# A change to a kernel

A Trainium2 kernel in Tile for eight cores. Each change is traced through the code before it is run; then its result is given, and at the end why.

## The inputs

From the reference program:

~~~python
D_MODEL = 1024
BATCH = 1
SEQ = 1024
DEPTH = 1
GRID_W = 64
N_ATT_HEADS = 8
ATT_HEAD_DIM = 64
D_ATT = N_ATT_HEADS * ATT_HEAD_DIM
WIN_H_MAX = 8
WIN_W = 16
Q_BLOCK_W = 16
KV_BLOCK_W = Q_BLOCK_W + WIN_W
N_COL_BLOCKS = GRID_W // Q_BLOCK_W
D_REC = D_MODEL
N_REC_BLOCKS = 16
REC_BLOCK = D_REC // N_REC_BLOCKS
CONV_W = 4
LRU_C = 8.0
N_DIR = 2
D_FF = 4 * D_MODEL
EPS = 1e-6
D_IN = 3 * D_ATT + 2 * D_REC + 2 * D_MODEL
SPLITS = [int(v) for v in np.cumsum([D_ATT, D_ATT, D_ATT, D_REC, D_REC, D_MODEL])]
kernel_name = "hybrid_natten_rglru_gated_encoder"
_drawn_inputs = setup_float32
def setup_float32(seed: int = 0) -> dict:
    key = jax.random.key(0)
    ks = jax.random.split(key, 20)
    f32 = jnp.float32
    nrm = lambda k, shape, fan_in: jax.random.normal(k, shape, f32) * (fan_in ** -0.5)
    x = jax.random.normal(ks[0], (BATCH, SEQ, D_MODEL), f32)
    ln1_g = 1.0 + 0.05 * jax.random.normal(ks[1], (DEPTH, D_MODEL), f32)
    w_in = nrm(ks[2], (DEPTH, D_MODEL, D_IN), D_MODEL)
    b_in = 0.02 * jax.random.normal(ks[3], (DEPTH, D_IN), f32)
    rpb = 0.02 * jax.random.normal(ks[4], (DEPTH, N_ATT_HEADS, 2 * WIN_H_MAX - 1, 2 * WIN_W - 1), f32)
    w_att_o = nrm(ks[5], (DEPTH, D_ATT, D_MODEL), D_ATT)
    conv_w = nrm(ks[6], (DEPTH, CONV_W, D_REC), CONV_W)
    conv_b = 0.02 * jax.random.normal(ks[7], (DEPTH, D_REC), f32)
    w_rg_a = nrm(ks[8], (DEPTH, N_DIR, N_REC_BLOCKS, REC_BLOCK, REC_BLOCK), REC_BLOCK)
    b_rg_a = 0.02 * jax.random.normal(ks[9], (DEPTH, N_DIR, D_REC), f32)
    w_rg_i = nrm(ks[10], (DEPTH, N_DIR, N_REC_BLOCKS, REC_BLOCK, REC_BLOCK), REC_BLOCK)
    b_rg_i = 0.02 * jax.random.normal(ks[11], (DEPTH, N_DIR, D_REC), f32)
    a_c = jax.random.uniform(ks[12], (DEPTH, N_DIR, D_REC), f32, 0.9, 0.999)
    a0 = a_c ** (1.0 / LRU_C)
    lru_lambda = jnp.log(a0) - jnp.log1p(-a0)
    w_rec_o = nrm(ks[13], (DEPTH, D_REC, D_MODEL), D_REC)
    w_out = nrm(ks[14], (DEPTH, D_MODEL, D_MODEL), D_MODEL)
    ln2_g = 1.0 + 0.05 * jax.random.normal(ks[15], (DEPTH, D_MODEL), f32)
    w_ff1 = nrm(ks[16], (DEPTH, D_MODEL, D_FF), D_MODEL)
    w_ff2 = nrm(ks[17], (DEPTH, D_FF, D_MODEL), D_FF)
    lnf_g = 1.0 + 0.05 * jax.random.normal(ks[18], (D_MODEL,), f32)
    return {"x": x, "ln1_g": ln1_g, "w_in": w_in, "b_in": b_in, "rpb": rpb,
            "w_att_o": w_att_o, "conv_w": conv_w, "conv_b": conv_b,
            "w_rg_a": w_rg_a, "b_rg_a": b_rg_a, "w_rg_i": w_rg_i, "b_rg_i": b_rg_i,
            "lru_lambda": lru_lambda, "w_rec_o": w_rec_o, "w_out": w_out,
            "ln2_g": ln2_g, "w_ff1": w_ff1, "w_ff2": w_ff2, "lnf_g": lnf_g}
def setup_float32(seed=0):
    import zlib
    import numpy as np
    out = dict(_drawn_inputs(seed))
    spreads = {}
    factors = {'rpb': 37.053, 'b_rg_a': 34.065, 'b_rg_i': 25.203}
    for name, (base, spread) in spreads.items():
        noise = np.random.default_rng([zlib.crc32(name.encode()), seed]).standard_normal(out[name].shape)
        drawn = base * np.exp(spread * noise) if base else spread * noise
        out[name] = __import__('jax').numpy.asarray(drawn.astype(out[name].dtype))
    for name, factor in factors.items():
        out[name] = (out[name] * factor).astype(out[name].dtype)
    return out
def setup_inputs():
    return {k: jnp.asarray(v).astype(jnp.bfloat16) for k, v in setup_float32(0).items()}
~~~

## The kernel

This version passes the check below. Lines that stand in the diff are not repeated here, as marked.

~~~python
import concourse.bass as bass
from concourse import mybir
from concourse.masks import make_identity
BF = mybir.dt.bfloat16
F32 = mybir.dt.float32
AF = mybir.ActivationFunctionType
OP = mybir.AluOpType
AX = mybir.AxisListType
C8 = ("core_a", "core_b", "hbm")
EPS = 1e-6
NEG = -1e30
def input_shard_spec():
    return {
        "x": (None, C8, None),
        "rpb": (None, C8, None, None),
        "conv_w": (None, None, C8),
        "conv_b": (None, C8),
        "w_rg_a": (None, None, C8, None, None),
        "b_rg_a": (None, None, C8),
        "w_rg_i": (None, None, C8, None, None),
        "b_rg_i": (None, None, C8),
        "lru_lambda": (None, None, C8),
    }
def kernel(tc, ins, outs):
# ... lines 25 to 34 stand in the diff
        psum = es.enter_context(tc.psum_pool(name="psum", bufs=8))
        dram = es.enter_context(tc.tile_pool(name="dram", bufs=1, space=bass.MemoryType.DRAM))
        ph1 = tc.sbuf_pool(name="ph1", bufs=1)
# ... lines 38 to 99 stand in the diff
            return bass.AP(tensor=tap.tensor, offset=tap.offset + off, ap=dims)
        def rpap(off, dims):
            return bass.AP(tensor=rp.tensor, offset=rp.offset + off, ap=dims)
        CS, NS = 1920, 480
        for n in (1, 2):
            nc.scalar.dma_start(out=tbap(n * NS, [[CS + 1, 16], [32, 15], [1, 16]]),
                                in_=rpap(7, [[0, 16], [31, 15], [1, 16]]))
        nc.scalar.dma_start(out=tbap(0, [[32, 15], [CS, 8], [1, 16]]),
                            in_=rpap(15, [[31, 15], [-1, 8], [1, 16]]))
        nc.scalar.dma_start(out=tbap(8 * CS, [[CS + 1, 8], [32, 15], [1, 16]]),
                            in_=rpap(7, [[0, 8], [31, 15], [1, 16]]))
        nc.scalar.dma_start(out=tbap(3 * NS + 8, [[CS + 1, 8], [32, 15], [1, 16]]),
# ... lines 112 to 207 stand in the diff
                j, kk = divmod(k, 2)
# ... lines 209 to 216 stand in the diff
                T.matmul(vk[:, 0:256].rearrange("p (g d) -> p g d", g=4), sel[:, n, par, :],
# ... lines 218 to 390 stand in the diff
        nc.sync.dma_start(out=outs[0][0].rearrange("(k p) c -> p k c", p=128), in_=allo[:])
~~~

## The check

Each version is built for the chip and then run in the instruction-level simulator with its race detector on. The run must end, and the outputs must be finite and agree with the reference within bounds. A version can fail by a data race, a semaphore race, a deadlock, NaN or inf, wrong values, a read of memory that it has not written, or a refusal by the build. The simulator fills memory that was never written with NaN and refuses most reads of bytes that still belong to an earlier tile. Tile gives a tile its slot at its first write; tiles of one tag take their slots in the order in which the code first writes them, while other ready work may be reordered; a deadlock over slots is found when the kernel is built.

## Change 1, to the kernel above

~~~diff
--- before.py
+++ after.py
@@ -25,10 +25,10 @@
     nc = tc.nc
     G = [list(range(8))]
     V, S, T, P = nc.vector, nc.scalar, nc.tensor, nc.gpsimd
-    pid = nc.sync.partition_id()
     import contextlib
     es = contextlib.ExitStack()
     with es:
+        es.enter_context(tc.manual_schedule())
         wp = es.enter_context(tc.sbuf_pool(name="wp", bufs=1))
         wm = es.enter_context(tc.sbuf_pool(name="wm", bufs=1))
         keep = es.enter_context(tc.sbuf_pool(name="keep", bufs=1))
@@ -38,62 +38,121 @@
         p1 = ph1.__enter__()
         def bank(name):
             return psum.tile([128, 512], F32, tag="bank", name=name)
-        hT = [p1.tile([128, 8, 256], BF, name=f"hT{j}") for j in range(4)]
+        def after(inst, other):
+            tc.add_manual_dep(inst.ins, other.ins.name,
+                              mybir.DependencyInfo(mybir.DependencyClass.Sync, mybir.DependencyReason.DATA),
+                              reason="weight load pacing")
         attR = keep.tile([64, 8, 128], BF, name="attR")
         recR = keep.tile([128, 8, 128], BF, name="recR")
         gaR = keep.tile([128, 8, 128], BF, name="gaR")
         grR = keep.tile([128, 8, 128], BF, name="grR")
         xs = keep.tile([128, 1024], BF, name="xs")
+        ident = keep.tile([128, 128], BF, name="ident")
+        ident2 = keep.tile([128, 128], BF, name="ident2")
+        cols = keep.tile([128, 48], F32, name="cols")
+        halfc = keep.tile([128, 48], F32, name="halfc")
+        ssq = keep.tile([128, 8], F32, name="ssq")
+        epst = keep.tile([128, 1], F32, name="epst")
+        quart = keep.tile([128, 1], F32, name="quart")
+        bq8 = keep.tile([128, 1], F32, name="bq8")
+        sp = keep.tile([128, 4, 2], F32, name="sp")
+        n4 = keep.tile([128, 2], F32, name="n4")
+        n8 = keep.tile([128, 2], F32, name="n8")
+        sm = keep.tile([128, 8, 4], F32, name="sm")
+        fin = keep.tile([128, 8], F32, name="fin")
+        rows1 = p1.tile([8, 128], BF, name="rows1")
+        rows = p1.tile([48, 128], BF, name="rows")
+        diagr = p1.tile([128, 128], BF, name="diagr")
+        junk = p1.tile([128, 1024], BF, name="junk")
+        zero = p1.tile([128, 512], BF, name="zero")
+        hown = p1.tile([128, 8, 128], BF, name="hown")
+        diag = p1.tile([128, 4, 128], BF, name="diag")
+        wg = p1.tile([128, 4, 128], BF, name="wg")
+        sel = p1.tile([128, 4, 2, 128], BF, name="sel")
+        wqk = p1.tile([128, 8, 2, 64], BF, name="wqk")
+        wv = p1.tile([128, 8, 64], BF, name="wv")
+        vnat = p1.tile([128, 8, 64], BF, name="vnat")
+        upad = p1.tile([128, 1028], BF, name="upad")
+        bias = [p1.tile([128, 4, 384], BF, name=f"bias{h}") for h in range(2)]
+        qT = p1.tile([64, 1024], BF, name="qT")
+        kT = p1.tile([64, 1024], BF, name="kT")
+        vsb = p1.tile([128, 4, 4, 64], BF, name="vsb")
+        prs = [p1.tile([128, 384], BF, name=f"pr{i}") for i in range(4)]
+        pTs = [p1.tile([128, 3, 128], BF, name=f"pT{i}") for i in range(4)]
+        attT = p1.tile([64, 1024], BF, name="attT")
+        ta = [p1.tile([128, 1024], F32, name=f"ta{d}") for d in range(2)]
+        ti = [p1.tile([128, 1024], BF, name=f"ti{d}") for d in range(2)]
+        a2 = [p1.tile([128, 1024], F32, name=f"a2{d}") for d in range(2)]
+        wu = p1.tile([128, 1024], F32, name="wu")
+        uc = p1.tile([128, 1024], BF, name="uc")
+        gy = p1.tile([128, 1024], BF, name="gy")
+        rec = p1.tile([128, 1024], BF, name="rec")
+        wi = [p1.tile([128, 8, 128], BF, name=f"wi{s}") for s in range(4)]
+        hT = [p1.tile([128, 8, 256], BF, name=f"hT{j}") for j in range(4)]
+        gt = [junk, p1.tile([128, 1024], BF, name="gt1")]
+        watt = wm.tile([128, 4, 1024], BF, name="watt", offset=0)
+        wrec = wm.tile([128, 8, 1024], BF, name="wrec", offset=8192)
+        wout = wm.tile([128, 8, 1024], BF, name="wout", offset=24576)
+        w1 = [wp.tile([128, 8, 512], BF, name=f"w1_{m}") for m in range(8)]
+        tb = dram.tile([16, 4, 15, 32], BF, name="tb")
         nc.sync.dma_start(out=xs[:], in_=ins["x"][0])
+        nc.sync.dma_start(out=rows1[:], in_=ins["ln1_g"][0].rearrange("(a c) -> a c", c=128))
+        pid = nc.sync.partition_id()
         w_in = ins["w_in"][0].rearrange("(k p) c -> p k c", p=128)
         w_big = w_in[:, :, 1536:5632].rearrange("p k (s c) -> p k s c", s=4)
         w_qkv = w_in[:, :, 0:1536].rearrange("p k (s c) -> p k s c", s=3)
-        wi = [p1.tile([128, 8, 128], BF, name=f"wi{s}") for s in range(4)]
-        wqk = p1.tile([128, 8, 2, 64], BF, name="wqk")
-        wv = p1.tile([128, 8, 64], BF, name="wv")
-        rows = p1.tile([48, 128], BF, name="rows")
+        b_in = ins["b_in"]
+        bqkv = b_in[:, 0:1536].rearrange("o (s c) -> o s c", s=3)
+        def ldwi(s):
+            return nc.sync.dma_start(out=wi[s][:], in_=w_big[:, :, s, bass.ds(pid * 128, 128)])
+        ldwi(0)
+        for s in range(2):
+            nc.sync.dma_start(out=wqk[:, :, s, :], in_=w_qkv[:, :, s, bass.ds(pid * 64, 64)])
+        V.memset(epst[:], EPS)
+        V.memset(zero[:], 0.0)
+        V.memset(bias[0][:], NEG)
         V.memset(rows[:], 0.0)
-        b_in = ins["b_in"]
-        nc.scalar.dma_start(out=rows[16:24, :], in_=ins["ln1_g"][0].rearrange("(a c) -> a c", c=128))
-        nc.scalar.dma_start(out=rows[24:32, :], in_=ins["ln2_g"][0].rearrange("(a c) -> a c", c=128))
-        nc.scalar.dma_start(out=rows[5:9, :], in_=ins["conv_w"][0])
-        nc.scalar.dma_start(out=rows[9:10, :], in_=ins["conv_b"][:])
-        nc.scalar.dma_start(out=rows[10:12, :], in_=ins["b_rg_a"][0])
-        nc.scalar.dma_start(out=rows[12:14, :], in_=ins["b_rg_i"][0])
-        nc.scalar.dma_start(out=rows[14:16, :], in_=ins["lru_lambda"][0])
-        bqkv = b_in[:, 0:1536].rearrange("o (s c) -> o s c", s=3)
+        make_identity(nc, ident[:])
+        S.activation(fin[:, 0:1], epst[:], AF.Sqrt)
+        tbf = tb[:].rearrange("a b c d -> a (b c d)")
+        nc.scalar.dma_start(out=tbf[:, 0:1536], in_=bias[0][0:16].rearrange("p n k -> p (n k)"))
+        nc.scalar.dma_start(out=tbf[:, 1536:1920], in_=bias[0][0:16, 0])
         nc.sync.dma_start(out=rows[1:5, :], in_=b_in[0, 1536:5632].rearrange("(s c) -> s c", s=4)[:, bass.ds(pid * 128, 128)])
         nc.sync.dma_start(out=rows[0:1, :].rearrange("o (s c) -> o s c", s=2), in_=bqkv[:, 0:2, bass.ds(pid * 64, 64)])
         nc.sync.dma_start(out=rows[32:33, 0:64], in_=bqkv[:, 2, bass.ds(pid * 64, 64)])
-        nc.sync.dma_start(out=wi[0][:], in_=w_big[:, :, 0, bass.ds(pid * 128, 128)])
-        for s in range(2):
-            nc.sync.dma_start(out=wqk[:, :, s, :], in_=w_qkv[:, :, s, bass.ds(pid * 64, 64)])
-        nc.sync.dma_start(out=wv[:], in_=w_qkv[:, :, 2, bass.ds(pid * 64, 64)])
-        for s in range(1, 4):
-            nc.sync.dma_start(out=wi[s][:], in_=w_big[:, :, s, bass.ds(pid * 128, 128)])
-        wg = p1.tile([128, 4, 128], BF, name="wg")
-        P.memset(wg[:], 0.0)
-        for b in range(2):
-            for gi, nm in enumerate(("w_rg_a", "w_rg_i")):
-                nc.scalar.dma_start(
-                    out=wg[b * 64:(b + 1) * 64, 2 * gi:2 * gi + 2, b * 64:(b + 1) * 64],
-                    in_=ins[nm][0][:, b].rearrange("d c e -> c d e"),
-                )
-        ident = keep.tile([128, 128], BF, name="ident")
-        make_identity(nc, ident[:])
-        sel = p1.tile([128, 4, 2, 128], BF, name="sel")
-        P.memset(sel[:], 0.0)
-        for n, c0 in enumerate((0, 8, 24, 32)):
-            for par in range(2):
-                P.tensor_copy(sel[:, n, par, par * 64:(par + 1) * 64].rearrange("p (r c) -> p r c", r=2),
-                              ident[:].rearrange("p (r c) -> p r c", r=2)[:, :, c0:c0 + 32])
-        bias = [p1.tile([128, 4, 384], BF, name=f"bias{h}") for h in range(2)]
-        for h in range(2):
-            P.memset(bias[h][:], NEG)
-        tb = dram.tile([16, 4, 15, 32], BF, name="tb")
-        tbf = tb[:].rearrange("a b c d -> a (b c d)")
-        nc.scalar.dma_start(out=tbf[:, 0:1536], in_=bias[0][0:16].rearrange("p n k -> p (n k)"))
-        nc.scalar.dma_start(out=tbf[:, 1536:1920], in_=bias[0][0:16, 0])
+        nc.gpsimd.dma_start(out=rows[24:32, :], in_=ins["ln2_g"][0].rearrange("(a c) -> a c", c=128))
+        nc.gpsimd.dma_start(out=rows[5:9, :], in_=ins["conv_w"][0])
+        nc.gpsimd.dma_start(out=rows[9:10, :], in_=ins["conv_b"][:])
+        nc.gpsimd.dma_start(out=rows[10:12, :], in_=ins["b_rg_a"][0])
+        wb = bank("warm")
+        for _ in range(7):
+            T.matmul(wb[:], zero[:, 0:128], zero[:], start=True, stop=True)
+        S.activation(junk[:], xs[:], AF.Square, accum_out=ssq[:, 0:1])
+        S.activation(ssq[:, 1:2], ssq[:, 0:1], AF.Sqrt, scale=1.0 / 1024, bias=epst[:])
+        pst1 = psum.tile([128, 8], BF, tag="bank", name="pst1")
+        T.transpose(pst1[:], rows1[:], ident[0:8, 0:8])
+        V.tensor_copy(cols[:, 16:24], pst1[:])
+        V.memset(bias[1][:], NEG)
+        V.reciprocal(ssq[:, 2:3], ssq[:, 1:2])
+        V.tensor_scalar(diagr[:], ident[:], ssq[:, 2:3], None, OP.mult)
+        ccm = tc.collective(
+            replica_groups=G, sems=8,
+            shared_outs=[t[:] for t in hT] + [attR[:], recR[:], gaR[:], grR[:]])
+        cc = ccm.__enter__()
+        for j in range(4):
+            ph = psum.tile([128, 2, 128], F32, tag="bank", name=f"ph{j}")
+            for kk in range(2):
+                T.matmul(ph[:, kk, :], xs[:, (2 * j + kk) * 128:(2 * j + kk + 1) * 128], diagr[:], start=True, stop=True)
+            V.tensor_tensor(hown[:, 2 * j:2 * j + 2, :], ph[:],
+                            cols[:, 16 + 2 * j:18 + 2 * j].unsqueeze(2).broadcast_to([128, 2, 128]), OP.mult)
+            inc = cc.remote_dma_broadcast_einops(
+                hT[j][:], hown[:, 2 * j:2 * j + 2, :].rearrange("p k f -> p (k f)"),
+                remote_sem=cc.sems[j], repeat="R p f -> S p R f")
+        wb2 = bank("warm2")
+        for _ in range(5):
+            T.matmul(wb2[:], zero[:, 0:128], zero[:], start=True, stop=True)
+        nc.gpsimd.dma_start(out=rows[12:14, :], in_=ins["b_rg_i"][0])
+        nc.gpsimd.dma_start(out=rows[14:16, :], in_=ins["lru_lambda"][0])
         tap = tb[:]
         rp = ins["rpb"][0, 0]
         def tbap(off, dims):
@@ -112,96 +171,95 @@
                             in_=rpap(7, [[0, 8], [31, 15], [1, 16]]))
         nc.scalar.dma_start(out=tbap(8 * CS + 3 * NS + 16, [[32, 15], [CS, 8], [1, 16]]),
                             in_=rpap(7, [[31, 15], [-1, 8], [1, 16]]))
-        for h in range(2):
-            for rl in range(8):
-                R = 8 * h + rl
-                rs = min(max(R - 4, 0), 8)
-                k0, d0 = rs - 4 * h, rs - R + 7
+        P.memset(wg[:], 0.0)
+        for b in range(2):
+            for gi, nm in enumerate(("w_rg_a", "w_rg_i")):
                 nc.scalar.dma_start(
-                    out=bias[h][rl * 16:(rl + 1) * 16, :, k0 * 32:(k0 + 8) * 32],
-                    in_=tap[:, :, d0:d0 + 8, :].rearrange("c n d k -> c n (d k)"),
+                    out=wg[b * 64:(b + 1) * 64, 2 * gi:2 * gi + 2, b * 64:(b + 1) * 64],
+                    in_=ins[nm][0][:, b].rearrange("d c e -> c d e"),
                 )
+        def bload(h, b0, nb, k0, d0):
+            dst = bias[h][b0 * 16:(b0 + nb) * 16, :, k0 * 32:(k0 + 8) * 32]
+            if nb == 1:
+                nc.scalar.dma_start(out=dst, in_=tap[:, :, d0:d0 + 8, :].rearrange("c n d k -> c n (d k)"))
+            else:
+                nc.scalar.dma_start(out=dst.rearrange("(r c) n k -> r c n k", c=16),
+                                    in_=tbap(d0 * 32, [[32, nb], [CS, 16], [NS, 4], [1, 256]]))
+        bload(0, 3, 5, 0, 3)
+        for R in (5, 6, 7):
+            bload(0, 7 - R, 1, R - 4, 3)
+        bload(1, 0, 4, 4, 0)
+        for R in (8, 9, 10, 11):
+            bload(1, 15 - R, 1, R - 8, 3)
         pst = psum.tile([128, 48], BF, tag="bank", name="pst")
         T.transpose(pst[:], rows[:], ident[0:48, 0:48])
-        cols = keep.tile([128, 48], F32, name="cols")
-        V.tensor_copy(cols[:], pst[:])
-        halfc = keep.tile([128, 48], F32, name="halfc")
-        V.tensor_scalar(halfc[:], cols[:], 0.5, None, OP.mult)
-        junk = p1.tile([128, 1024], BF, name="junk", tag="jx", bufs=2)
-        ssq = keep.tile([128, 8], F32, name="ssq")
-        S.activation(junk[:], xs[:], AF.Square, accum_out=ssq[:, 0:1])
-        epst = keep.tile([128, 1], F32, name="epst")
-        V.memset(epst[:], EPS)
-        S.activation(ssq[:, 1:2], ssq[:, 0:1], AF.Sqrt, scale=1.0 / 1024, bias=epst[:])
-        V.reciprocal(ssq[:, 2:3], ssq[:, 1:2])
-        hx = p1.tile([128, 1024], BF, name="hx", tag="jx", bufs=2)
-        V.tensor_scalar(hx[:], xs[:], ssq[:, 2:3], None, OP.mult)
-        hown = p1.tile([128, 8, 128], BF, name="hown")
-        for j in range(4):
-            ph = psum.tile([128, 2, 128], BF, tag="bank", name="ph")
-            for kk in range(2):
-                T.transpose(ph[:, kk, :], hx[:, (2 * j + kk) * 128:(2 * j + kk + 1) * 128], ident[:])
-            V.tensor_tensor(hown[:, 2 * j:2 * j + 2, :], ph[:],
-                            cols[:, 16 + 2 * j:18 + 2 * j].unsqueeze(2).broadcast_to([128, 2, 128]), OP.mult)
-        ccm = tc.collective(
-            replica_groups=G, sems=8,
-            shared_outs=[t[:] for t in hT] + [attR[:], recR[:], gaR[:], grR[:]])
-        cc = ccm.__enter__()
-        for j in range(4):
-            inc = cc.remote_dma_broadcast_einops(
-                hT[j][:], hown[:, 2 * j:2 * j + 2, :].rearrange("p k f -> p (k f)"),
-                remote_sem=cc.sems[j], repeat="R p f -> S p R f")
-        for j in range(4):
-            cc.wait_inc(cc.sems[j], inc, acquire=[hT[j][:]])
+        V.tensor_copy(cols[:, 0:16], pst[:, 0:16])
+        V.tensor_copy(cols[:, 24:48], pst[:, 24:48])
+        V.tensor_scalar(halfc[:, 0:16], cols[:, 0:16], 0.5, None, OP.mult)
+        V.tensor_scalar(bq8[:], cols[:, 0:1], 0.125, None, OP.mult)
         lam = cols[:, 14:16]
-        sp = keep.tile([128, 4, 2], F32, name="sp")
         V.tensor_scalar(sp[:, 0], lam, -1.0, 0.0, OP.mult, OP.max)
         V.scalar_tensor_tensor(sp[:, 1], lam, -1.0, lam, OP.mult, OP.min)
+        for j in range(4):
+            V.tensor_scalar(diag[:, j, :], ident[:], cols[:, 5 + j:6 + j], None, OP.mult)
         S.activation(sp[:, 1], sp[:, 1], AF.Exp)
         S.activation(sp[:, 2], sp[:, 1], AF.Ln, bias=1.0)
         V.tensor_tensor(sp[:, 3], sp[:, 0], sp[:, 2], OP.add)
-        n4 = keep.tile([128, 2], F32, name="n4")
         V.tensor_scalar(n4[:], sp[:, 3], -4.0, None, OP.mult)
-        diag = p1.tile([128, 4, 128], BF, name="diag")
+        V.tensor_scalar(n8[:], n4[:], 2.0, None, OP.mult)
+        V.memset(quart[:], 0.25)
+        V.memset(upad[:, 0:2], 0.0)
+        V.memset(upad[:, 1026:1028], 0.0)
+        S.activation(fin[:, 1:2], epst[:], AF.Tanh)
+        P.memset(sel[:], 0.0)
+        for n, c0 in enumerate((0, 8, 24, 32)):
+            for par in range(2):
+                P.tensor_copy(sel[:, n, par, par * 64:(par + 1) * 64].rearrange("p (r c) -> p r c", r=2),
+                              ident[:].rearrange("p (r c) -> p r c", r=2)[:, :, c0:c0 + 32])
+        P.tensor_scalar(ident2[:], ident[:], 2.0, None, OP.mult)
         for j in range(4):
-            V.tensor_scalar(diag[:, j, :], ident[:], cols[:, 5 + j:6 + j], None, OP.mult)
-        def wload(name, src, kt, width, per, pool=None, **kw):
-            t = (pool or wp).tile([128, kt, width], BF, name=name, **kw)
-            v = src.rearrange("(k p) c -> p k c", p=128)
-            for k in range(0, kt, per):
-                nc.sync.dma_start(out=t[:, k:k + per], in_=v[:, k:k + per])
-            return t
-        watt = wload("watt", ins["w_att_o"][0], 4, 1024, 2, pool=wm, offset=0)
-        wrec = wload("wrec", ins["w_rec_o"][0], 8, 1024, 2, pool=wm, offset=8192)
-        wout = wload("wout", ins["w_out"][0], 8, 1024, 2, pool=wm, offset=24576)
-        w1 = wload("w1", ins["w_ff1"][0], 8, 4096, 1)
+            cc.wait_inc(cc.sems[j], inc, acquire=[hT[j][:]])
         def zmm(ps, w, j, n, kk):
-            T.matmul(ps[:].rearrange("p (a b) -> p a b", a=4), w,
-                     hT[j][:, 4 * n:4 * n + 4, kk * 128:(kk + 1) * 128],
-                     start=(j == 0 and kk == 0), stop=(j == 3 and kk == 1))
-        Ms = [lambda k: wi[0][:, k, :], lambda k: wqk[:, k].rearrange("p s c -> p (s c)"),
-              lambda k: wi[1][:, k, :]]
-        zps = [[bank(f"z{m}{n}") for n in range(2)] for m in range(3)]
+            return T.matmul(ps[:].rearrange("p (a b) -> p a b", a=4), w,
+                            hT[j][:, 4 * n:4 * n + 4, kk * 128:(kk + 1) * 128],
+                            start=(j == 0 and kk == 0), stop=(j == 3 and kk == 1))
+        Ms = [lambda k: wi[0][:, k, :], lambda k: wqk[:, k].rearrange("p s c -> p (s c)")]
+        zps = [[bank(f"z{m}{n}") for n in range(2)] for m in range(2)]
         for j in range(4):
-            for m in range(3):
+            for m in range(2):
                 for n in range(2):
                     for kk in range(2):
-                        zmm(zps[m][n], Ms[m](2 * j + kk), j, n, kk)
-        upad = p1.tile([128, 1028], BF, name="upad")
-        V.memset(upad[:, 0:2], 0.0)
-        V.memset(upad[:, 1026:1028], 0.0)
-        qT = p1.tile([64, 1024], BF, name="qT")
-        kT = p1.tile([64, 1024], BF, name="kT")
-        bq8 = keep.tile([128, 1], F32, name="bq8")
-        V.tensor_scalar(bq8[:], cols[:, 0:1], 0.125, None, OP.mult)
-        gy = p1.tile([128, 1024], BF, name="gy")
+                        mm = zmm(zps[m][n], Ms[m](2 * j + kk), j, n, kk)
+                        if j == 3 and m == 0 and n == 0 and kk == 0:
+                            got = mm
+        stream = []
+        def ld(out, in_, extra=None):
+            d = nc.sync.dma_start(out=out, in_=in_)
+            if len(stream) >= 3:
+                after(d, stream[-3])
+            if extra is not None:
+                after(d, extra)
+            stream.append(d)
+            return d
+        ld(wv[:], w_qkv[:, :, 2, bass.ds(pid * 64, 64)], got)
+        for s in range(1, 4):
+            ld(wi[s][:], w_big[:, :, s, bass.ds(pid * 128, 128)])
+        for t, nm, kt in ((watt, "w_att_o", 4), (wrec, "w_rec_o", 8), (wout, "w_out", 8)):
+            v = ins[nm][0].rearrange("(k p) c -> p k c", p=128)
+            for k in range(0, kt, 2):
+                ld(t[:, k:k + 2], v[:, k:k + 2])
+        v1 = ins["w_ff1"][0].rearrange("(k p) c -> p k c", p=128)
+        for m in range(8):
+            for kh in range(2):
+                ld(w1[m][:, 4 * kh:4 * kh + 4], v1[:, 4 * kh:4 * kh + 4, m * 512:(m + 1) * 512])
         for n in range(2):
             sl = slice(n * 512, (n + 1) * 512)
             V.tensor_scalar(upad[:, 2 + n * 512:2 + (n + 1) * 512], zps[0][n][:], cols[:, 1:2], None, OP.add)
-            S.activation(qT[:, sl].rearrange("p (m r c) -> p r m c", m=4, r=8),
+            S.activation(qT[:, sl].rearrange("p (m r c) -> p r m c", m=4, r=8)[:, ::-1],
                          zps[1][n][0:64, :].rearrange("p (r m c) -> p r m c", r=8, m=4), AF.Identity, bias=bq8[0:64], scale=0.125)
+        for n in range(2):
+            sl = slice(n * 512, (n + 1) * 512)
             V.tensor_scalar(kT[:, sl], zps[1][n][64:128, :], cols[64:128, 0:1], None, OP.add)
-        vnat = p1.tile([128, 8, 64], BF, name="vnat")
         vb = bank("vb")
         for R in range(8):
             for k in range(8):
@@ -209,8 +267,79 @@
                 T.matmul(vb[:, R * 64:(R + 1) * 64], hT[j][:, R, kk * 128:(kk + 1) * 128], wv[:, k, :],
                          start=(k == 0), stop=(k == 7))
         S.copy(vnat[:].rearrange("p r d -> p (r d)"), vb[:])
-        vsb = p1.tile([128, 4, 4, 64], BF, name="vsb")
+        for n in range(2):
+            cb = bank(f"cv{n}")
+            for j in range(4):
+                T.matmul(cb[:], diag[:, j, :], upad[:, n * 512 + j:n * 512 + j + 512], start=(j == 0), stop=(j == 3))
+            V.tensor_scalar(uc[:, n * 512:(n + 1) * 512], cb[:], cols[:, 9:10], None, OP.add)
         cstart = [0, 8, 24, 32]
+        def scores(i):
+            h, n = divmod(i, 4)
+            sc = bank(f"sc{i}")
+            c0 = cstart[n]
+            T.matmul(sc[:, 0:384], ident[:], bias[h][:, n, :], start=True, stop=False)
+            kv = kT[:].rearrange("p (r c) -> p r c", c=64)[:, 4 * h:4 * h + 12, c0:c0 + 32]
+            T.matmul(sc[:, 0:384].rearrange("p (a b) -> p a b", b=32), qT[:, i * 128:(i + 1) * 128], kv, start=False, stop=True)
+            V.tensor_reduce(sm[:, i, 0:1], sc[:, 0:384], AX.X, OP.max, negate=True)
+            return sc
+        def softm(i, sc):
+            pr = prs[i % 4]
+            S.activation(pr[:], sc[:, 0:384], AF.Exp, bias=sm[:, i, 0:1], accum_out=sm[:, i, 1:2])
+            V.reciprocal(sm[:, i, 2:3], sm[:, i, 1:2])
+            P.tensor_scalar(pr[:], pr[:], sm[:, i, 2:3], None, OP.mult)
+        avs = {}
+        def pv(i):
+            h, n = divmod(i, 4)
+            pr, pT = prs[i % 4], pTs[i % 4]
+            pt_ = psum.tile([128, 3, 128], BF, tag="bank", name=f"ptp{i}")
+            for t in range(3):
+                T.transpose(pt_[:, t, :], pr[:, t * 128:(t + 1) * 128], ident[:])
+            V.tensor_copy(pT[:], pt_[:])
+            return pT
+        def pvm(i):
+            h, n = divmod(i, 4)
+            pT = pTs[i % 4]
+            if n == 0:
+                avs[h] = bank(f"av{h}")
+            av = avs[h]
+            for t in range(3):
+                T.matmul(av[0:64, n * 128:(n + 1) * 128], vsb[:, h + t, n, :], pT[:, t, :],
+                         start=(t == 0), stop=(t == 2))
+        def attout(h):
+            V.tensor_scalar(
+                attT[:, h * 512:(h + 1) * 512].rearrange("p (r n c) -> p n r c", r=8, n=4)[:, :, ::-1],
+                avs[h][0:64, :].rearrange("p (n r c) -> p n r c", n=4, r=8), cols[0:64, 32:33], None, OP.add)
+        def gates(d):
+            for n in range(2):
+                sl = slice(n * 512, (n + 1) * 512)
+                ga_ = bank(f"ga{d}{n}")
+                T.matmul(ga_[:], wg[:, d, :], uc[:, sl], start=True, stop=True)
+                S.activation(ta[d][:, sl], ga_[:], AF.Tanh, bias=halfc[:, 10 + d:11 + d], scale=0.5)
+            for n in range(2):
+                sl = slice(n * 512, (n + 1) * 512)
+                gi_ = bank(f"gi{d}{n}")
+                T.matmul(gi_[:], wg[:, 2 + d, :], uc[:, sl], start=True, stop=True)
+                S.activation(ti[d][:, sl], gi_[:], AF.Tanh, bias=halfc[:, 12 + d:13 + d], scale=0.5)
+        def zfull(w, name):
+            ps = [bank(f"{name}{n}") for n in range(2)]
+            for n in range(2):
+                for k in range(8):
+                    zmm(ps[n], w[:, k, :], k // 2, n, k % 2)
+            return ps
+        sc = {}
+        sc[0] = scores(0)
+        sc[1] = scores(1)
+        gates(0)
+        softm(0, sc[0])
+        softm(1, sc[1])
+        gates(1)
+        sc[2] = scores(2)
+        sc[3] = scores(3)
+        for d in range(2):
+            S.activation(a2[d][:], ta[d][:], AF.Exp, bias=n8[:, d:d + 1], scale=n8[:, d:d + 1])
+            V.tensor_scalar(a2[d][:], a2[d][:], 1.0, None, OP.min)
+        softm(2, sc[2])
+        softm(3, sc[3])
         for n in range(4):
             vk = bank(f"vk{n}")
             for par in range(2):
@@ -218,173 +347,145 @@
                          vnat[:].rearrange("p (g t) d -> p g t d", t=2)[:, :, par, :],
                          start=(par == 0), stop=(par == 1))
             S.copy(vsb[:, :, n, :], vk[:, 0:256].rearrange("p (g d) -> p g d", g=4))
-        uc = p1.tile([128, 1024], BF, name="uc")
-        for n in range(2):
-            cb = bank(f"cv{n}")
-            for j in range(4):
-                T.matmul(cb[:], diag[:, j, :], upad[:, n * 512 + j:n * 512 + j + 512], start=(j == 0), stop=(j == 3))
-            V.tensor_scalar(uc[:, n * 512:(n + 1) * 512], cb[:], cols[:, 9:10], None, OP.add)
-        for n in range(2):
-            S.activation(gy[:, n * 512:(n + 1) * 512], zps[2][n][:], AF.Gelu_apprx_tanh, bias=cols[:, 2:3])
-        hs = []
-        tas, tis = [], []
+        yps = zfull(wi[1], "zy")
         for d in range(2):
-            ta = p1.tile([128, 1024], F32, name=f"ta{d}")
-            ti = p1.tile([128, 1024], BF, name=f"ti{d}")
-            for n in range(2):
-                sl = slice(n * 512, (n + 1) * 512)
-                ga_ = bank(f"ga{d}{n}")
-                T.matmul(ga_[:], wg[:, d, :], uc[:, sl], start=True, stop=True)
-                gi_ = bank(f"gi{d}{n}")
-                T.matmul(gi_[:], wg[:, 2 + d, :], uc[:, sl], start=True, stop=True)
-                S.activation(ta[:, sl], ga_[:], AF.Tanh, bias=halfc[:, 10 + d:11 + d], scale=0.5)
-                S.activation(ti[:, sl], gi_[:], AF.Tanh, bias=halfc[:, 12 + d:13 + d], scale=0.5)
-            tas.append(ta)
-            tis.append(ti)
-        n8 = keep.tile([128, 2], F32, name="n8")
-        V.tensor_scalar(n8[:], n4[:], 2.0, None, OP.mult)
-        a2s = []
+            S.activation(ta[d][:], ta[d][:], AF.Exp, bias=n4[:, d:d + 1], scale=n4[:, d:d + 1])
+        for i in range(4):
+            pv(i)
+            sc[4 + i] = scores(4 + i)
+            pvm(i)
+        attout(0)
+        for i in range(4, 8):
+            softm(i, sc[i])
         for d in range(2):
-            a2 = p1.tile([128, 1024], F32, name=f"a2{d}")
-            S.activation(a2[:], tas[d][:], AF.Exp, bias=n8[:, d:d + 1], scale=n8[:, d:d + 1])
-            S.activation(tas[d][:], tas[d][:], AF.Exp, bias=n4[:, d:d + 1], scale=n4[:, d:d + 1])
-            V.tensor_scalar(a2[:], a2[:], 1.0, None, OP.min)
-            a2s.append(a2)
-        quart = keep.tile([128, 1], F32, name="quart")
-        V.memset(quart[:], 0.25)
+            S.activation(a2[d][:], a2[d][:], AF.Sqrt, bias=quart[:], scale=-0.25)
+        for n in range(2):
+            S.activation(gy[:, n * 512:(n + 1) * 512], yps[n][:], AF.Gelu_apprx_tanh, bias=cols[:, 2:3])
         for d in range(2):
-            S.activation(a2s[d][:], a2s[d][:], AF.Sqrt, bias=quart[:], scale=-0.25)
-            wu = p1.tile([128, 1024], F32, name="wu")
-            V.scalar_tensor_tensor(wu[:], tis[d][:], 1.0, uc[:], OP.add, OP.mult)
-            V.tensor_tensor(wu[:], wu[:], a2s[d][:], OP.mult)
-            h_ = a2s[d]
+            V.scalar_tensor_tensor(wu[:], ti[d][:], 1.0, uc[:], OP.add, OP.mult)
+            V.tensor_tensor(wu[:], wu[:], a2[d][:], OP.mult)
             if d == 0:
-                V.tensor_tensor_scan(h_[:], tas[d][:], wu[:], 0.0, OP.mult, OP.add)
+                V.tensor_tensor_scan(a2[d][:], ta[d][:], wu[:], 0.0, OP.mult, OP.add)
+                for i in range(4, 8):
+                    pv(i)
+                    pvm(i)
+                attout(1)
             else:
-                V.tensor_tensor_scan(h_[:, ::-1], tas[d][:, ::-1], wu[:, ::-1], 0.0, OP.mult, OP.add)
-            hs.append(h_)
-        V.tensor_tensor(hs[0][:], hs[0][:], hs[1][:], OP.add)
-        rec = p1.tile([128, 1024], BF, name="rec")
-        V.tensor_tensor(rec[:], hs[0][:], gy[:], OP.mult)
+                V.tensor_tensor_scan(a2[d][:, ::-1], ta[d][:, ::-1], wu[:, ::-1], 0.0, OP.mult, OP.add)
+        V.tensor_tensor(a2[0][:], a2[0][:], a2[1][:], OP.add)
+        V.tensor_tensor(rec[:], a2[0][:], gy[:], OP.mult)
         def a2a(dst, src, sem):
-            inc = cc.remote_dma_broadcast_einops(
+            return cc.remote_dma_broadcast_einops(
                 dst[:], src[:].rearrange("p (s f) -> p s f", s=8), remote_sem=cc.sems[sem],
                 rearrange="R p S f -> S p R f")
-            cc.wait_inc(cc.sems[sem], inc, acquire=[dst[:]])
-        a2a(recR, rec, 4)
-        attT = p1.tile([64, 1024], BF, name="attT")
-        sm = keep.tile([128, 8, 4], F32, name="sm")
-        for h in range(2):
-            av = bank(f"av{h}")
-            for n in range(4):
-                i = 4 * h + n
-                sc = bank(f"sc{i}")
-                c0 = cstart[n]
-                qv = qT[:, i * 128:(i + 1) * 128]
-                kv = kT[:].rearrange("p (r c) -> p r c", c=64)[:, 4 * h:4 * h + 12, c0:c0 + 32]
-                T.matmul(sc[:, 0:384].rearrange("p (a b) -> p a b", b=32), qv, kv, start=True, stop=False)
-                T.matmul(sc[:, 0:384], ident[:], bias[h][:, n, :], start=False, stop=True)
-                V.tensor_reduce(sm[:, i, 0:1], sc[:, 0:384], AX.X, OP.max, negate=True)
-                pr = p1.tile([128, 384], BF, name="pr", bufs=4)
-                S.activation(pr[:], sc[:, 0:384], AF.Exp, bias=sm[:, i, 0:1], accum_out=sm[:, i, 1:2])
-                V.reciprocal(sm[:, i, 2:3], sm[:, i, 1:2])
-                V.tensor_scalar(pr[:], pr[:], sm[:, i, 2:3], None, OP.mult)
-                pt_ = psum.tile([128, 3, 128], BF, tag="bank", name=f"ptp{i}")
-                for t in range(3):
-                    T.transpose(pt_[:, t, :], pr[:, t * 128:(t + 1) * 128], ident[:])
-                pT = p1.tile([128, 3, 128], BF, name="pT", bufs=4)
-                V.tensor_copy(pT[:], pt_[:])
-                for t in range(3):
-                    T.matmul(av[0:64, n * 128:(n + 1) * 128], vsb[:, h + t, n, :], pT[:, t, :],
-                             start=(t == 0), stop=(t == 2))
-            V.tensor_scalar(
-                attT[:, h * 512:(h + 1) * 512].rearrange("p (r n c) -> p n r c", r=8, n=4),
-                av[0:64, :].rearrange("p (n r c) -> p n r c", n=4, r=8), cols[0:64, 32:33], None, OP.add)
-        a2a(attR, attT, 5)
-        for gi, (dst, sem) in enumerate(((gaR, 6), (grR, 7))):
-            gt = p1.tile([128, 1024], BF, name=f"gt{gi}", tag="jx", bufs=2)
-            gps = [bank(f"g{gi}{n}") for n in range(2)]
-            for k in range(8):
-                j, kk = divmod(k, 2)
-                for n in range(2):
-                    zmm(gps[n], wi[2 + gi][:, k, :], j, n, kk)
-            for n in range(2):
-                S.activation(gt[:, n * 512:(n + 1) * 512], gps[n][:], AF.Tanh, bias=halfc[:, 3 + gi:4 + gi], scale=0.5)
-            a2a(dst, gt, sem)
+        i5 = a2a(attR, attT, 5)
+        gps = zfull(wi[2], "zga")
+        for n in range(2):
+            S.activation(gt[0][:, n * 512:(n + 1) * 512], gps[n][:], AF.Tanh, bias=halfc[:, 3:4], scale=0.5)
+        i6 = a2a(gaR, gt[0], 6)
+        gps = zfull(wi[3], "zgr")
+        for n in range(2):
+            S.activation(gt[1][:, n * 512:(n + 1) * 512], gps[n][:], AF.Tanh, bias=halfc[:, 4:5], scale=0.5)
+        i4 = a2a(recR, rec, 4)
+        i7 = a2a(grR, gt[1], 7)
+        cc.wait_inc(cc.sems[5], i5, acquire=[attR[:]])
+        cc.wait_inc(cc.sems[6], i6, acquire=[gaR[:]])
+        cc.wait_inc(cc.sems[4], i4, acquire=[recR[:]])
+        cc.wait_inc(cc.sems[7], i7, acquire=[grR[:]])
         ccm.__exit__(None, None, None)
         ph1.__exit__(None, None, None)
         p2 = es.enter_context(tc.sbuf_pool(name="p2", bufs=1, reuse_waits="tile"))
-        w2 = wload("w2", ins["w_ff2"][0], 32, 1024, 4, pool=p2)
+        w2 = [p2.tile([128, 4, 1024], BF, name=f"w2_{g}") for g in range(8)]
         lnf = p2.tile([128, 1024], BF, name="lnf")
-        nc.sync.dma_start(out=lnf[:], in_=ins["lnf_g"][:].unsqueeze(0).broadcast_to([128, 1024]))
         attK = p2.tile([128, 4, 128], BF, name="attK")
-        ar = attR[:].rearrange("p (a b) f -> p a b f", b=2)
-        V.tensor_copy(attK[0:64], ar[:, :, 0, :])
-        V.tensor_copy(attK[64:128], ar[:, :, 1, :])
         mix = p2.tile([128, 8, 128], BF, name="mix")
-        for hf in range(2):
-            ya = bank(f"ya{hf}")
-            yr = bank(f"yr{hf}")
-            for mi in range(4):
-                m = 4 * hf + mi
-                for k in range(4):
-                    T.matmul(ya[:, mi * 128:(mi + 1) * 128], watt[:, k, m * 128:(m + 1) * 128], attK[:, k, :],
-                             start=(k == 0), stop=(k == 3))
-                for k in range(8):
-                    T.matmul(yr[:, mi * 128:(mi + 1) * 128], wrec[:, k, m * 128:(m + 1) * 128], recR[:, k, :],
-                             start=(k == 0), stop=(k == 7))
-            hs4 = slice(4 * hf, 4 * hf + 4)
-            t1 = p2.tile([128, 512], F32, name="t1")
-            t2 = p2.tile([128, 512], F32, name="t2")
-            V.scalar_tensor_tensor(t1[:], gaR[:, hs4].rearrange("p a b -> p (a b)"), 1.0, ya[:], OP.add, OP.mult)
-            V.scalar_tensor_tensor(t2[:], grR[:, hs4].rearrange("p a b -> p (a b)"), 1.0, yr[:], OP.add, OP.mult)
-            V.tensor_tensor(mix[:, hs4].rearrange("p a b -> p (a b)"), t1[:], t2[:], OP.add)
+        t1 = [p2.tile([128, 256], F32, name=f"t1{g}") for g in range(4)]
+        t2 = [p2.tile([128, 256], F32, name=f"t2{g}") for g in range(2)]
         x2 = p2.tile([128, 1024], F32, name="x2")
         x2b = p2.tile([128, 1024], BF, name="x2b")
         x2T = p2.tile([128, 8, 128], BF, name="x2T")
         junk2 = p2.tile([128, 512], BF, name="junk2")
+        act = wm.tile([128, 32, 128], BF, name="act", offset=0)
+        rls = [p2.tile([128, 512], BF, name=f"rl{i}") for i in range(2)]
+        v2 = ins["w_ff2"][0].rearrange("(k p) c -> p k c", p=128)
+        for g in range(8):
+            for kh in range(2):
+                ld(w2[g][:, 2 * kh:2 * kh + 2], v2[:, 4 * g + 2 * kh:4 * g + 2 * kh + 2])
+        ld(lnf[:], ins["lnf_g"][:].unsqueeze(0).broadcast_to([128, 1024]))
+        ar = attR[:].rearrange("p (a b) f -> p a b f", b=2)
+        V.tensor_copy(attK[0:64], ar[:, :, 0, :])
+        V.tensor_copy(attK[64:128], ar[:, :, 1, :])
+        yab = [bank(f"ya{h}") for h in range(2)]
+        for m in range(8):
+            for k in range(4):
+                T.matmul(yab[m // 4][:, (m % 4) * 128:(m % 4 + 1) * 128], watt[:, k, m * 128:(m + 1) * 128], attK[:, k, :],
+                         start=(k == 0), stop=(k == 3))
+        for g in range(4):
+            V.scalar_tensor_tensor(t1[g][:], gaR[:, 2 * g:2 * g + 2].rearrange("p a b -> p (a b)"), 1.0,
+                                   yab[g // 2][:, (g % 2) * 256:(g % 2 + 1) * 256], OP.add, OP.mult)
+        po = [bank(f"po{n}") for n in range(2)]
+        for n in range(2):
+            T.matmul(po[n][:], ident2[:], xs[:, n * 512:(n + 1) * 512], start=True, stop=False)
+        for g in range(4):
+            yr = bank(f"yr{g}")
+            for m in (2 * g, 2 * g + 1):
+                for k in range(8):
+                    T.matmul(yr[:, (m % 2) * 128:(m % 2 + 1) * 128], wrec[:, k, m * 128:(m + 1) * 128], recR[:, k, :],
+                             start=(k == 0), stop=(k == 7))
+            V.scalar_tensor_tensor(t2[g % 2][:], grR[:, 2 * g:2 * g + 2].rearrange("p a b -> p (a b)"), 1.0,
+                                   yr[:, 0:256], OP.add, OP.mult)
+            V.tensor_tensor(mix[:, 2 * g:2 * g + 2].rearrange("p a b -> p (a b)"), t1[g][:], t2[g % 2][:], OP.add)
+        for ks in (range(0, 6), range(6, 8)):
+            for n in range(2):
+                for k in ks:
+                    T.matmul(po[n][:], mix[:, k, :], wout[:, k, n * 512:(n + 1) * 512], start=False, stop=(k == 7))
+        for q in range(4):
+            n = q // 2
+            S.activation(x2b[:, q * 256:(q + 1) * 256], po[n][:, (q % 2) * 256:(q % 2 + 1) * 256], AF.Copy, scale=0.5)
+            px = psum.tile([128, 2, 128], BF, tag="bank", name=f"px{q}")
+            for t in range(2):
+                T.transpose(px[:, t, :], x2b[:, (2 * q + t) * 128:(2 * q + t + 1) * 128], ident[:])
+            V.tensor_tensor(x2T[:, 2 * q:2 * q + 2, :], px[:],
+                            cols[:, 24 + 2 * q:26 + 2 * q].unsqueeze(2).broadcast_to([128, 2, 128]), OP.mult)
         for n in range(2):
             sl = slice(n * 512, (n + 1) * 512)
-            po = bank(f"po{n}")
-            for k in range(8):
-                T.matmul(po[:], mix[:, k, :], wout[:, k, sl], start=(k == 0), stop=(k == 7))
-            V.scalar_tensor_tensor(x2[:, sl], po[:], 0.5, xs[:, sl], OP.mult, OP.add)
-            S.copy(x2b[:, sl], x2[:, sl])
-            px = psum.tile([128, 4, 128], BF, tag="bank", name=f"px{n}")
-            for t in range(4):
-                T.transpose(px[:, t, :], x2b[:, (4 * n + t) * 128:(4 * n + t + 1) * 128], ident[:])
-            V.tensor_tensor(x2T[:, 4 * n:4 * n + 4, :], px[:],
-                            cols[:, 24 + 4 * n:28 + 4 * n].unsqueeze(2).broadcast_to([128, 4, 128]), OP.mult)
+            V.tensor_scalar(x2[:, sl], po[n][:], 0.5, None, OP.mult)
             S.activation(junk2[:], x2[:, sl], AF.Square, accum_out=ssq[:, 3 + n:4 + n])
         V.tensor_tensor(ssq[:, 3:4], ssq[:, 3:4], ssq[:, 4:5], OP.add)
         V.tensor_scalar(ssq[:, 3:4], ssq[:, 3:4], 1.0 / 1024, EPS, OP.mult, OP.add)
         V.reciprocal(ssq[:, 5:6], ssq[:, 3:4])
-        act = p2.tile([128, 32, 128], BF, name="act")
         for mg in range(8):
             fb = bank(f"f{mg}")
             for mi in range(4):
-                m = 4 * mg + mi
                 for k in range(8):
-                    T.matmul(fb[:, mi * 128:(mi + 1) * 128], w1[:, k, m * 128:(m + 1) * 128], x2T[:, k, :],
+                    T.matmul(fb[:, mi * 128:(mi + 1) * 128], w1[mg][:, k, mi * 128:(mi + 1) * 128], x2T[:, k, :],
                              start=(k == 0), stop=(k == 7))
-            rl_ = p2.tile([128, 512], BF, name="rl", bufs=2)
+            rl_ = rls[mg % 2]
             S.activation(rl_[:], fb[:], AF.Relu)
             V.tensor_tensor(act[:, 4 * mg:4 * mg + 4].rearrange("p a b -> p (a b)"), rl_[:], rl_[:], OP.mult)
-        y = wm.tile([128, 1024], F32, name="y", offset=0)
+        S.activation(fin[:, 3:4], epst[:], AF.Sqrt)
+        y = wm.tile([128, 1024], F32, name="y", offset=8192)
+        yl = wm.tile([128, 1024], F32, name="yl", offset=12288)
+        ob = wm.tile([128, 1024], BF, name="ob", offset=16384)
+        allo = wm.tile([128, 8, 1024], BF, name="allo", offset=18432)
+        pf = [bank(f"pf{n}") for n in range(2)]
+        def ff2(n, k):
+            T.matmul(pf[n][:], act[:, k, :], w2[k // 4][:, k % 4, n * 512:(n + 1) * 512], start=(k == 0), stop=(k == 31))
+        for k in range(24):
+            for n in range(2):
+                ff2(n, k)
         for n in range(2):
             sl = slice(n * 512, (n + 1) * 512)
-            po = bank(f"pf{n}")
-            for k in range(32):
-                T.matmul(po[:], act[:, k, :], w2[:, k, sl], start=(k == 0), stop=(k == 31))
-            V.scalar_tensor_tensor(y[:, sl], po[:], ssq[:, 5:6], x2[:, sl], OP.mult, OP.add)
+            for k in range(24, 32):
+                ff2(n, k)
+            V.scalar_tensor_tensor(y[:, sl], pf[n][:], ssq[:, 5:6], x2[:, sl], OP.mult, OP.add)
             S.activation(junk2[:], y[:, sl], AF.Square, accum_out=ssq[:, 6 + n:7 + n])
-        fin = keep.tile([128, 4], F32, name="fin")
+            (P if n == 0 else V).tensor_tensor(yl[:, sl], y[:, sl], lnf[:, sl], OP.mult)
         V.tensor_tensor(fin[:, 0:1], ssq[:, 6:7], ssq[:, 7:8], OP.add)
         S.activation(fin[:, 1:2], fin[:, 0:1], AF.Sqrt, scale=1.0 / 1024, bias=epst[:])
         V.reciprocal(fin[:, 2:3], fin[:, 1:2])
-        ob = wm.tile([128, 1024], BF, name="ob", offset=4096)
-        V.scalar_tensor_tensor(ob[:], y[:], fin[:, 2:3], lnf[:], OP.mult, OP.mult)
-        allo = wm.tile([128, 8, 1024], BF, name="allo", offset=8192)
+        S.activation(ob[:, 0:512], yl[:, 0:512], AF.Copy, scale=fin[:, 2:3])
+        V.tensor_scalar(ob[:, 512:1024], yl[:, 512:1024], fin[:, 2:3], None, OP.mult)
         with tc.collective(replica_groups=G, shared_outs=[allo[:]], sems=1) as c2:
             inc = c2.remote_dma_broadcast_einops(allo[:], ob[:], remote_sem=c2.sems[0], repeat="R p f -> S p R f")
             c2.wait_inc(c2.sems[0], inc, acquire=[allo[:]])
~~~

### Trace

1. Hunks in order.
 - Head: `pid` moves down, and `tc.manual_schedule()` is entered.
 - Setup: all `keep` and `p1` tiles are declared early, with new `rows1`, `diagr`, `zero`, `ident2`. `w1` becomes eight tiles. ln1 gets its own transpose into `cols[:, 16:24]`. RMS scaling becomes a matmul with `diagr`. Two warm-up banks are added. The `hT` broadcasts on sems 0..3 move earlier.
 - Bias: `bload` merges row loads, and query rows are reversed in `bias`, `qT` and `attout`.
 - Loads: `ld` chains weight loads with `after`.
 - Middle: conv, scores, softmax, gates and the y projection are reordered over the 8 PSUM banks. Exchanges go out as sems 5, 6, 4, 7.
 - Tail: `act` moves into `wm` at offset 0; `y`, `yl`, `ob`, `allo` get new offsets. The residual enters `po` through `ident2`. ff2 is split at k=24.

2. Does the row reversal agree in its three places? The qT line views `p r m c` and takes `[:, ::-1]`, so row r goes to block 7-r. `attout` reverses r on its destination, which undoes that. For bias h=0, `bload(0, 3, 5, 0, 3)` gives block 3 d0=3 (R=4) up to block 7 d0=7 (R=0). The old formula gives rs=0, d0=7-R: the same numbers. R=5 goes to block 2 with k0=1, d0=3; old rs=1, d0=1-5+7=3. For h=1, blocks 0..3 take k0=4, d0=0..3, which are R=15..12, and the old d0 is 15-R. R=8 goes to block 7 with k0=0, d0=3. R=11 goes to block 4 with k0=3. All sixteen rows match.

3. Is the merged DMA's addressing sound? The source is `[[32, nb], [CS, 16], [NS, 4], [1, 256]]`: 1920 elements per column, 480 per block, and d advancing by 32 per row. It matches `tap[:, :, d0:d0 + 8, :]`. The destination `dst.rearrange("(r c) n k -> r c n k", c=16)` has r stepping 16 partitions and c stepping one partition in a non-leading dim. The Trainium skill's DMA page warns that such an SBUF-side pattern builds but mis-addresses on the chip, because the partition comes from dim 0 alone, unless the destination is walked through a shape register. In flat indexing the 80 or 64 partitions are exactly the intended ones. The printed lines do not show which lowering or simulator model applies. This stays an open risk of wrong bias values, two DMAs wide.

4. Do the banks run out or form a cycle? Tiles take a free slot at first write.
 - First trips: `warm`, `pst1`, four `ph`, `warm2`, `pst` are eight, all drained or finished before the z banks need them.
 - Middle: gates(0) holds sc0, sc1 and four gate banks, 6 in all. Both `sc` are read by softm before gates(1).
 - Fullest point, at sc7: zy0, zy1, sc4, sc5, sc6, av0 live, plus sc7 is 7; ptp3 is drained by the V copy in `pv(3)`, and even counted it makes 8.
 - Afterwards softm 4..7 frees four, the Gelus free zy, and attout(0) frees av0.
 - Tail: two `po` live with at most four `yr`, then `px`, `f`, `pf`.
 No first write needs a bank whose reader is written later.

5. Accumulation flags. `sc` starts with ident by bias over 384 columns, then adds q by k with `start=False`. The order is swapped, the region is the same. `po` starts with ident2 by xs, then k=0..7 add. `av`, `yab`, `yr`, `vb` complete each column group before starting the next in that bank, so a cleared bit cannot hurt an open group. The PSUM page's rule on two open groups is kept.

6. Values of the new arithmetic. `xs` chunk transposed by `diagr` gives channel by token times 1/rms, as before. 2·xs plus the projection, times 0.5, equals the old `po*0.5 + xs`. `halfc[:, 0:16]` covers indices 3, 4 and 10..13. `cols` receives 0:16, 16:24 and 24:48 from the two transposes; rows 16..23 stay zeroed and are not copied. `yl` scaled by `fin[:, 2:3]` is the old final product.

7. Reuse of scratch. `prs[i % 4]` at i=4 is written by softm(4), after pv(0) transposed the old one. `pTs` at i=4 follows pvm(0). `gt[0]` is `junk`, whose only earlier writer is the Square. `wu` for d=1 follows the d=0 scan on V. `ta` is overwritten by exp n4 only after both a2 exps read it.

8. SBUF total in bytes. wp 65,536 and wm 40,960. keep: 8,192 + 2,048 + 512 + 384 plus small tiles, about 11,520. p1: about 93,984, with hT 16,384, wi 8,192, the f32 work tiles 20,480 and `upad` padded to 2,080. Sum 212,000, against about 212,800. It fits by about 800 bytes.

9. `wm` overlap. `act` 0..8192 covers `watt`; its first write is in the ff1 loop, after the `yab` matmuls. `y`, `yl`, `ob` lie in 8192..18432 over `wrec`. `allo` 18432..34816 covers the rest of `wrec` and part of `wout`, whose last reads are the `po` matmuls. Slot at first write, plus entry to `c2` after those reads in program order, orders them.

10. Queues and semaphores. `ld` waits on the third-last load and the first on `got`, a PE matmul that needs only earlier loads. No load waits on a later one. Sems 0..7 each carry one exchange and one wait. Waits 5, 6, 4, 7 come after all four sends, so no core waits before sending. Each `acquire` precedes its reader: hT before zmm, attR before attK.

11. Engine legality. P's compute touches only SBUF (`wg`, `pr`, `sel`, `ident2`, `yl` among others). `rows` DMAs on gpsimd follow the V memset. A Copy with a pointer scale reads an SBUF column; the skill gives ACTIVATE per-partition scales.

12. Weighing. Ordering, banks, space and values close. The riskiest new access is the split-partition destination in `bload`. The flat address check in steps 2 and 3 matches every row, but the page's warning leaves wrong values as the likeliest failure. The tight space sum comes next. A pass is the forecast, with that reservation.

Verdict before the run: it passes the check (chance of passing: 66 in 100).

### Result

The version read memory that it had not written, or went out of bounds.

~~~text
concourse.bass_interp.WorkerFailure: Worker process crashed during simulation: 1 (exit code 1), 2 (exit code 1), 3 (exit code 1), 4 (exit code 1), 5 (exit code 1), 6 (exit code 1), 7 (exit code 1), 8 (exit code 1)
Worker 1 raised ValueError: bias0_144: access pattern [[24576, 5], [384, 64], [1, 256]] at element offset 73728, with 2-byte elements, spans bytes [0, 48896) of each partition, counted from the tensor's first byte there, but the tensor's bytes there are [0, 3072). On trn2 a run past the end does not wrap into the next partition: it lands on whatever is allocated after the tensor in the same one. Keep the access inside the tensor, or allocate one tensor that covers the whole range
(The other workers' errors are in this exception's `raised`, and on stderr.)
~~~

## Trying a fix

Step 3 found it. `bload(0, 3, 5, 0, 3)` starts at 48 × 1536 = 73728; its row step is 16 × 1536 = 24576, and columns and `n` fold into `[384, 64]`. The repair must keep partitions in dim 0: one 16-partition DMA per row, also for `bload(1, 0, 4, 4, 0)`.

~~~diff
--- before.py
+++ after.py
@@ -180,10 +180,8 @@
                 )
         def bload(h, b0, nb, k0, d0):
-            dst = bias[h][b0 * 16:(b0 + nb) * 16, :, k0 * 32:(k0 + 8) * 32]
-            if nb == 1:
-                nc.scalar.dma_start(out=dst, in_=tap[:, :, d0:d0 + 8, :].rearrange("c n d k -> c n (d k)"))
-            else:
-                nc.scalar.dma_start(out=dst.rearrange("(r c) n k -> r c n k", c=16),
-                                    in_=tbap(d0 * 32, [[32, nb], [CS, 16], [NS, 4], [1, 256]]))
+            for r in range(nb):
+                nc.scalar.dma_start(
+                    out=bias[h][(b0 + r) * 16:(b0 + r + 1) * 16, :, k0 * 32:(k0 + 8) * 32],
+                    in_=tap[:, :, d0 + r:d0 + r + 8, :].rearrange("c n d k -> c n (d k)"))
         bload(0, 3, 5, 0, 3)
         for R in (5, 6, 7):
~~~

Each DMA now covers 16 consecutive partitions, four blocks and 256 elements, the form of the passing kernel. Row r takes block b0 + r and d0 + r, so all sixteen blocks keep their values; the largest slice ends at 7 + 8 = 15. The scalar queue gets sixteen bias loads instead of nine, and no tile is added. The build already passed its space and slot tests. A race or a wrong value later in the reordered body, hidden by this stop, is the remaining risk. Chance of passing: 82 in 100.

The patched version passed the check.

The message names only the first merged call, `bload(0, 3, 5, 0, 3)`; that `bload(1, 0, 4, 4, 0)` has the same fault follows from its same form. The run confirms that with one 16-partition DMA per row at both calls the fault is gone and the rest of the change passes; the patched version was not run on a chip. The patch cures the fault. It gives up the merging of row loads in `bload`, so the scalar queue issues sixteen bias loads, and keeps the row reversal and everything else.

## Why change 1 failed

Only the leading dim of an SBUF-side access pattern selects partitions; every later dim runs on inside the partition. The Trainium skill's DMA page gives this rule, and also the one that a run past the tensor's end does not wrap. Before the change, one DMA per row of 16 partitions kept the partitions in dim 0.

A chip would be harmed: the skill page reports, measured on trn2, that such data lands in unrelated SBUF bytes. Its exemption for a destination walked through a DGE shape register finds no support in `bload`, whose bounds are Python constants. This DMA on a chip: not run.

The trace in hindsight. Step 3 reached the line and cited the right rule, then let "In flat indexing the 80 or 64 partitions are exactly the intended ones" stand beside it, and called the lowering unknown. The byte span was never formed, though `[128, 4, 384]`, `c=16` and the 256 elements of the slice in `dst` give it. Step 3 did note that r steps 16 partitions, but did not conclude that the leading dim would then reach only five partitions in the first call and four in the second.

Step 2's "All sixteen rows match" is right for the blocks, `k0` and `d0`, and the patched version keeps them, but it says nothing of where the two merged DMAs write. Step 12 named this access as riskiest yet forecast a pass, with wrong values as the likeliest failure; the run stopped on the bounds.

Step 10 argues that waits after all four sends keep cores from blocking. By default `cc.wait_inc` executes nothing and holds no engine; it orders later accesses of the buffers in `acquire=`. Step 10 also says that `got` needs only earlier loads; that matmul reads `hT[3]` too, which the broadcasts of all eight cores fill.

Step 8's sum of 212,000 bytes follows from its own figures, and step 4's peak of 8 banks recounts correctly.

To carry over. When a change merges DMAs by splitting the partition axis of an SBUF tile, as in `(r c) n k -> r c n k`, write out the step and count of each dim, let dim 0 alone pick partitions, and compare the span of the rest with the tile's bytes per partition. Agreement under flat indexing does not close that check.
